# A change to a kernel

A Trainium2 kernel in raw Bass. Each change is traced through the code before it is run; then its result is given, and at the end why.

## The inputs

From the reference program:

~~~python
D_MODEL = 1024
BATCH = 1
SEQ = 256
DEPTH = 2
DEC_BATCH = 8
DEC_SEQ = 1
PAST_LEN = 1024
PAGE_SIZE = 128
N_A_LAYERS = DEPTH // 2
N_B_LAYERS = DEPTH - N_A_LAYERS
CHUNK = 128
GATE_WIDTH = 2 * D_MODEL
N_GATE_GROUPS = 8
GROUP_WIDTH = GATE_WIDTH // N_GATE_GROUPS
HEAD_DIM = 128
N_HEADS = D_MODEL // HEAD_DIM
ROT_DIM = HEAD_DIM // 4
ROPE_THETA = 500000.0
MOBA_BLOCK = 256
MOBA_TOPK = 3
Q_BLOCK = 64
N_EXPERT_GROUPS = 4
EXPERTS_PER_GROUP = 4
N_EXPERTS = N_EXPERT_GROUPS * EXPERTS_PER_GROUP
EXPERT_TOPK = 2
EXPERT_FF = D_MODEL // 2
EPS = 1e-6
kernel_name = 'hybrid_gmlp_moba_hmoe_step'
~~~

The reference program's inputs, by name, type and shape:

~~~text
x_prompt: float32 [1, 256, 1024]
x_sample: float32 [8, 1, 1024]
cache_k: float32 [80, 128, 8, 128]
cache_v: float32 [80, 128, 8, 128]
page_table: int32 [8, 8]
a_norm_g: float32 [1, 1024]
a_w_in: float32 [1, 1024, 4096]
a_ln_g: float32 [1, 2048]
a_ln_b: float32 [1, 2048]
a_w_s: float32 [1, 8, 128, 128]
a_b_s: float32 [1, 8, 128]
a_w_out: float32 [1, 2048, 1024]
kv_norm_g: float32 [1024]
w_kv: float32 [1024, 2048]
k_norm_g: float32 [128]
b_norm_g: float32 [1, 1024]
b_w_q: float32 [1, 1024, 1024]
q_norm_g: float32 [1, 128]
b_w_o: float32 [1, 1024, 1024]
moe_norm_g: float32 [2, 1024]
moe_w_rg: float32 [2, 1024, 4]
moe_b_rg: float32 [2, 4]
moe_w_re: float32 [2, 1024, 16]
moe_b_re: float32 [2, 16]
moe_w_gate: float32 [2, 16, 1024, 512]
moe_w_up: float32 [2, 16, 1024, 512]
moe_w_down: float32 [2, 16, 512, 1024]
~~~

## The kernel

This version passes the check below. Parts that the changes do not touch are left out, as marked.

~~~python
from contextlib import ExitStack
import concourse.bass as bass
from concourse import mybir
F32, I32 = mybir.dt.float32, mybir.dt.int32
ACT, ALU, AX = mybir.ActivationFunctionType, mybir.AluOpType, mybir.AxisListType
P = 128
D = 1024
KT = D // P
NP_TOK, NS = 256, 8
T = NP_TOK + NS
TILES = [(0, P), (P, P), (2 * P, NS)]
GW = 2 * D
CT = GW // P
NG = 8
H, HD = 8, 128
ROT = HD // 4
# ... lines 17 to 19 left out
NPAGE, PAGE, NBLK = 8, 128, 4
CAP = 64
LIMIT = CAP
# ... lines 23 to 28 stand in the diff
    at, off = {}, 0
    for name, n in [("ident", P), ("ones", P), ("earlier", P), ("causal", 3 * P), ("iota", CAP), ("rot", ROT),
                    ("cos", T), ("sin", T), ("pick", 2 * NBLK), ("first", EPG), ("blk", NBLK), ("valid", 3)]:
# ... lines 32 to 34 left out
def constants():
# ... lines 36 to 49 left out
    half = ROT // 2
# ... lines 51 to 69 left out
class Chain:
    def __init__(self, eng, sem):
        self.eng, self.sem, self.base, self.n = eng, sem, 0, 0
    def ran(self, ins):
        self.n += 1
        return ins.then_inc(self.sem, 1)
    def wait(self):
        self.eng.wait_ge(self.sem, self.base + self.n)
    def link(self, ins):
        self.ran(ins)
        self.wait()
def wait_for(eng, sem, n):
    if not isinstance(n, int) or n > 0:
        eng.wait_ge(sem, n)
def bc(ap, shape):
    return ap.to_broadcast(list(shape))
def program(nc, a, o):
    ctx = ExitStack()
    with ctx:
        def sb(name, shape, dt=F32):
            return ctx.enter_context(nc.sbuf_tensor(name, list(shape), dt))
        def sem(name):
            return ctx.enter_context(nc.semaphore(name))
        W = sb("ring", [P, 8, SLOT])
        xT = sb("xT", [P, KT, T])
# ... lines 95 to 99 left out
        ident, ones, earlier = const("ident"), const("ones"), const("earlier")
        gains = sb("gains", [P, 5, KT])
        G_A, G_M, G_KV, G_B = 0, 1, 3, 4
        hgain = sb("hgain", [P, 2])
# ... lines 104 to 107 left out
        rstd = sb("rstd", [P, T])
# ... lines 109 to 112 left out
        def region(off, *shape):
            n = 1
            for s in shape:
                n *= s
            assert off + n <= ARENA, (off, n)
            v = A[:, off:off + n]
            if len(shape) == 1:
                return v
            names = "abc"[:len(shape)]
            return v.rearrange(f"p ({' '.join(names)}) -> p {' '.join(names)}", **dict(zip(names, shape)))
# ... lines 123 to 170 left out
        hk, hq = region(0, KT, T), region(2112, KT, T)
        kq = region(4224, 2 * H, T)
        krows = region(8448, 3, D)
        vrows = region(11520, 3, D)
        sqB = region(8448, KT, T)
        sqh = region(14592, 2, T)
# ... lines 177 to 187 stand in the diff
        mx3, rs3, ri3 = region(9600, 2), region(9602, 2), region(9604, 2)
        sc = region(9608, 2, NPAGE + 1, H)
        pe4 = region(9752, 2, NPAGE + 1, 32)
        ov = region(10328, 512)
        gsum, eqb, drop = region(10840, NBLK, H), region(10872, NBLK, H), region(10904, NBLK, H)
        mnb, vmb, pmx, mall, rsum, den, rden, tmp8 = (region(10936 + 8 * i, H) for i in range(8))
        dg = region(11000, H)
# ... lines 195 to 200 stand in the diff
        V_SLOT = [4, 0, 2, 4, 2, 4, 2, 4]
        filled, before = [0] * 8, {}
        def stage(name, first, slots=2, each=16, times=1):
# ... lines 204 to 223 left out
        full = [sem(f"full{s}") for s in range(8)]
        def arrived(eng, name, slot, nth=1, each=16):
            eng.wait_ge(full[slot], before[name][slot] + each * nth)
        c_load, x_load, g_load, page_load = sem("c_load"), sem("x_load"), sem("g_load"), sem("page_load")
        ga_load, ws_load = sem("ga_load"), sem("ws_load")
        eps_set, wr_made, ws_masked = sem("eps_set"), sem("wr_made"), sem("ws_masked")
        ws_turned, ws_kept, d8_made = sem("ws_turned"), sem("ws_kept"), sem("d8_made")
        x_turned, x_kept = sem("x_turned"), sem("x_kept")
        sq_made, ss_out, rms_made, rstd_made, h_made = (sem(n) for n in
                                                        ["sq_made", "ss_out", "rms_made", "rstd_made", "h_made"])
        v_out, v_gelu, v_turned, v_kept = sem("v_out"), sem("v_gelu"), sem("v_turned"), sem("v_kept")
        mv_made, vsd_made, ln_load, ln_used, ln_done = (sem(n) for n in
# ... lines 236 to 242 stand in the diff
            return [sem(f"{name}{l}") for l in L2]
        lgT_out, lgT_made, lg_out, hr_out, hr_kept = (sem(n) for n in ["lgT_out", "lgT_made", "lg_out", "hr_out", "hr_kept"])
        soft_in, soft_out, chose_made, rank_out, many_set, moe_done = (sem(n) for n in [
# ... lines 246 to 251 left out
            "dr_lo", "dr_hi", "sT_out", "sT_made", "y_out", "y_added"])
        gb_made, gcol_out, gcol_made, gD_out, sD_made, hD_made, yD_out, yD_added = (pair_of(n) for n in [
            "gb_made", "gcol_out", "gcol_made", "gD_out", "sD_made", "hD_made", "yD_out", "yD_added"])
# ... lines 255 to 266 stand in the diff
        y_turned, yr_made = sem("y_turned"), sem("yr_made")
        block = ctx.enter_context(nc.Block())
        def w_rows(ap, k):
            return ap.rearrange("(p k) n -> p k n", k=k)
        def slot(s, k):
            return W[:, s, :].rearrange("p (k n) -> p k n", k=k)
        @block.sync
        def _(sp):
            sp.dma_start(xr[:, 0:2, :], a["x_prompt"][0].rearrange("(t p) d -> p t d", p=P)).then_inc(x_load, 16)
            sp.dma_start(xr[0:NS, 2, :], a["x_sample"].rearrange("b s d -> (b s) d")).then_inc(x_load, 16)
            w_in = w_rows(a["a_w_in"][0], KT)
            for q in range(4):
                sp.dma_start(slot(q, 2), w_in[:, 2 * q:2 * q + 2, GW:2 * GW]).then_inc(full[q], 16)
            for q in range(4):
                sp.dma_start(slot(4 + q, 2), w_in[:, 2 * q:2 * q + 2, 0:GW]).then_inc(full[4 + q], 16)
            w_out = a["a_w_out"][0].rearrange("(c p) n -> p c n", p=P)
            sp.wait_ge(v_out, CT)
            for q in range(4):
                sp.dma_start(slot(q, 4), w_out[:, 4 * q:4 * q + 4, :]).then_inc(full[q], 16)
            def experts(layer):
# ... lines 287 to 289 left out
                def load_gate(i):
                    first = GATE0[layer] if isinstance(i, int) and i == 0 else GATE[layer]
                    for e in range(2):
                        sp.dma_start(W[:, first + e, :], gate[bass.ds(2 * i + e, 1)].rearrange("e p n -> (e p) n"))\
                            .then_inc(full[first + e], 16)
                def load_up(i):
                    for e in range(2):
                        sp.dma_start(W[:, UP[layer] + e, :], up[bass.ds(2 * i + e, 1)].rearrange("e p n -> (e p) n"))\
                            .then_inc(full[UP[layer] + e], 16)
                def load_down(i):
                    for e in range(2):
                        sp.dma_start(slot(DOWN[layer] + e, FT),
                                     down[bass.ds(2 * i + e, 1)].rearrange("e p f n -> (e p) f n"))\
# ... lines 303 to 309 stand in the diff
                else:
                    sp.wait_ge(pv_out, NS)
                load_down(0)
                if layer == 1:
                    sp.wait_ge(wo_out, KT)
                load_gate(1)
                sp.wait_ge(up_out[layer], 1)
                load_up(1)
                sp.wait_ge(down_out[layer], 1)
                load_down(1)
                with sp.Fori(2, NPAIR) as i:
                    sp.wait_ge(gate_out[layer], i)
                    load_gate(i)
                    sp.wait_ge(up_out[layer], i)
                    load_up(i)
                    sp.wait_ge(down_out[layer], i)
                    load_down(i)
            sp.wait_ge(u_out, CT)
            experts(0)
            def load_square(w, first):
                for q in range(2):
                    sp.dma_start(slot(first + q, 4), w[:, 4 * q:4 * q + 4, :]).then_inc(full[first + q], 16)
            w_kv = w_rows(a["w_kv"], KT)
            load_square(w_kv[:, :, 0:D], W_K)
            sp.wait_ge(gate_out[0], NPAIR)
            load_square(w_rows(a["b_w_q"][0], KT), W_Q)
            sp.wait_ge(up_out[0], NPAIR)
            load_square(w_kv[:, :, D:2 * D], W_V)
            sp.wait_ge(page_load, 16)
            def load_pages(pool, s, first):
                for g in range(NPAGE):
                    page = sp.value_load(pages[0:1, s * NPAGE + g:s * NPAGE + g + 1],
                                         min_val=0, max_val=pool.shape[0] - 1)
                    sp.dma_start(W[:, first + g // 4, (g % 4) * D:(g % 4 + 1) * D],
# ... lines 344 to 358 stand in the diff
            experts(1)
            sp.wait_ge(stored, 16 * 7)
            sp.wait_ge(k_stored, 16 * 2)
        @block.gpsimd
        def _(pool):
# ... lines 364 to 367 left out
            for l in L2:
                for src, lo, n in ((raw_g[l], 0, NGRP), (raw_e[l], NGRP, NE)):
                    nc.gpsimd.tensor_copy(wr[:, l, :, lo:lo + n], src).then_inc(wr_made, 1)
# ... lines 371 to 381 left out
            def moe(l):
# ... lines 383 to 386 left out
                with pool.Else():
                    def weigh(i):
# ... lines 389 to 393 left out
                        nc.gpsimd.tensor_tensor(ghot, hot, bc(gates[:, :, bass.ds(2 * i, 2)].unsqueeze(3),
                                                              [P, 3, 2, CAP]), ALU.mult).then_inc(ghot_made[l], 1)
# ... lines 396 to 398 left out
                pool.nop()
            moe(0)
# ... lines 401 to 407 stand in the diff
                pool.dma_start(o[kname + "_sample"].rearrange("b s h d -> (b s) (h d)"),
                               rows[0:NS, 2, :]).then_inc(s_, 16)
                if kname == "k":
                    pool.wait_ge(k_stored, 32)
                    nc.gpsimd.memset(pe4, 0.0).then_inc(pad_set, 1)
            moe(1)
            for t, (t0, n) in enumerate(TILES):
                pool.wait_ge(yr_made, 2 * (t + 1))
                dst = o["y_prompt"][0, t0:t0 + n, :] if t < 2 else o["y_sample"].rearrange("b s d -> (b s) d")
                pool.dma_start(dst, yr[0:n, t, :]).then_inc(stored, 16)
        @block.scalar
        def _(act):
            act.dma_start(C[:, :], a["consts"]).then_inc(c_load, 16)
            act.dma_start(gains[:, G_A, :], a["a_norm_g"][0].rearrange("(p k) -> p k", k=KT)).then_inc(ga_load, 16)
            act.wait_ge(eps_set, 1)
            def square_and_root(n, sq, ready, base):
                for k in range(KT):
                    act.wait_ge(ready, base + k + 1)
                    nc.scalar.activation(sq[:, k, :], xT[:, k, :], ACT.Square).then_inc(sq_made, 1)
# ... lines 427 to 432 left out
            for i, g in ((G_M, a["moe_norm_g"][0]), (G_M + 1, a["moe_norm_g"][1]), (G_KV, a["kv_norm_g"]),
                         (G_B, a["b_norm_g"][0])):
                act.dma_start(gains[:, i, :], g.rearrange("(p k) -> p k", k=KT)).then_inc(g_load, 16)
            act.dma_start(hgain[:, 0:1], a["k_norm_g"].rearrange("(p k) -> p k", k=1)).then_inc(g_load, 16)
            act.dma_start(hgain[:, 1:2], a["q_norm_g"][0].rearrange("(p k) -> p k", k=1)).then_inc(g_load, 16)
# ... lines 438 to 451 left out
            nc.scalar.activation(vrstd, mv[:, :, 1], ACT.Sqrt, bias=eps[:, 0:1]).then_inc(vsd_made, 1)
# ... lines 453 to 455 left out
            def moe(l):
                act.wait_ge(lgT_out, l + 1)
                act.wait_ge(g_load, 16 * SMALL_LOADS)
                nc.scalar.activation(lgT[0:NGRP + NE, :], PB[3][0:NGRP + NE, 0:T], ACT.Identity,
                                     bias=rbias[:, l:l + 1]).then_inc(lgT_made, 1)
                for i in range(6):
                    t, half = divmod(i, 2)
# ... lines 463 to 467 left out
                nc.scalar.activation(ex, ex, ACT.Exp).then_inc(soft_out, 1)
                act.wait_ge(soft_in, 2 * l + 2)
                nc.scalar.activation(e2, e2, ACT.Exp).then_inc(soft_out, 1)
# ... lines 471 to 481 left out
                with act.Else():
# ... lines 483 to 486 left out
                    def pair(i, last):
# ... lines 488 to 495 left out
                        nc.scalar.activation(dr[:, 0:512], PB[4][:, :], ACT.Copy).then_inc(dr_lo[l], 1)
# ... lines 497 to 505 left out
            def rows_copy(g, rows):
                for t, (_, n) in enumerate(TILES):
                    act.wait_ge(rows_out, g + 1)
                    nc.scalar.activation(rows[0:n, t, 512 * (g % 2):512 * (g % 2 + 1)], PB[4 + t][0:n, :], ACT.Copy)\
                        .then_inc(rows_kept, 1)
            for g in range(2 * H + 1):
                if g < 2 * H:
# ... lines 513 to 519 stand in the diff
                        act.wait_ge(kq_normed, g - 1)
                    nc.scalar.activation(rmh, PB[2][:, 0:T], ACT.Sqrt, bias=eps[:, 0:1], scale=1.0 / HD)\
# ... lines 522 to 561 stand in the diff
        @block.tensor
        def _(pe):
            mm, tr = nc.tensor.matmul, nc.tensor.transpose
            pe.wait_ge(c_load, 16)
            pe.wait_ge(x_load, 32)
            def sum_square(n, sq, k):
                pe.wait_ge(sq_made, KT * n + k + 1)
                last = mm(PB[2][:, 0:T], ones, sq[:, k, :], start=(k == 0), stop=(k == KT - 1))
# ... lines 570 to 581 left out
            def turn_mixing():
# ... lines 583 to 588 left out
                mm(PB[2][0:NS, 0:NG], ones[0:1, 0:NS], wsr[0:1, :, 0], start=True, stop=True).then_inc(ws_turned, 1)
# ... lines 590 to 600 left out
            def half_of_w_in(name, base, out, gelu, after):
                for j in range(CT):
                    if j >= 2:
                        pe.wait_ge(gelu, j - 1)
                    for k in range(KT):
                        if j == 0:
                            pe.wait_ge(h_made, k + 1)
# ... lines 608 to 650 left out
            def moe(l, n_norm, h_count):
# ... lines 652 to 661 left out
                def rows(i):
                    t, half = divmod(i, 2)
                    t0, n = TILES[t]
                    if i >= 4:
                        pe.wait_ge(hr_kept, 6 * l + i - 3)
                    for q in range(4):
                        last = tr(PB[4 + i % 4][0:n, q * P:(q + 1) * P], hT[:, 4 * half + q, t0:t0 + n], ident)
                    last.then_inc(hr_out, 1)
# ... lines 670 to 725 left out
                with pe.Else():
# ... lines 727 to 747 left out
                    def pair(i, first, last_pair):
# ... lines 749 to 781 left out
                        for f in range(FT):
                            for half in range(2):
                                for e in range(2):
                                    last = mm(PB[4 + half][64 * e:64 * e + 64, :], heT[:, f, CAP * e:CAP * (e + 1)],
                                              slot(down[0] + e, FT)[:, f, 512 * half:512 * (half + 1)],
# ... lines 787 to 795 left out
                    if l == 0:
                        sum_square(2, sqB, KT - 2)
# ... lines 798 to 817 stand in the diff
                            w, h = slot(W_K + k // 4, 4)[:, k % 4, g * HD:(g + 1) * HD], hk
                        else:
# ... lines 820 to 826 stand in the diff
                    if g >= 2:
                        pe.wait_ge(kq_rms, g - 1)
                    mm(PB[2][:, 0:T], ones, sqh[:, (g - 1) % 2, :], start=True, stop=True).then_inc(kq_ss, 1)
                if 2 <= g < 2 * H + 2:
                    pe.wait_ge(kq_normed, g - 1)
                    if g >= 3:
                        pe.wait_ge(kq_made, g - 2)
# ... lines 834 to 898 stand in the diff
                    v_slot = V_SLOT[s - 1]
                    if s >= 2:
                        pe.wait_ge(ov_made, s - 1)
                    for g in range(NPAGE):
                        if g % 4 == 0:
                            arrived(pe, f"V{s - 1}", v_slot + g // 4, each=64)
                        for half in range(2):
                            q = 2 * (g % 2) + half
                            last = mm(PB[4][32 * q:32 * q + 32, :], pe4[:, c, g, :],
# ... lines 908 to 928 stand in the diff
                for h in range(H):
                    if j == 0 and h % 4 == 0:
                        arrived(pe, "w_o", W_O + h // 4)
                    last = mm(PB[j % 2][:, 0:T], slot(W_O + h // 4, 4)[:, h % 4, j:D:KT], aT[:, h, :],
# ... lines 933 to 940 left out
            for i in range(6):
                t, half = divmod(i, 2)
                t0, n = TILES[t]
# ... lines 944 to 949 left out
        def _(dve):
# ... lines 951 to 955 left out
            for k in range(KT):
                dve.wait_ge(x_turned, k + 1)
                v.tensor_copy(xT[:, k, :], PB[k % 2][:, 0:T]).then_inc(x_kept, 1)
            dve.wait_ge(ga_load, 16)
            def normed(n, targets):
                dve.wait_ge(rms_made, n + 1)
                v.reciprocal(rstd[:, :], rms[:, :]).then_inc(rstd_made, 1)
                dve.wait_ge(rstd_made, n + 1)
                for dst, g in targets:
                    for k in range(KT):
                        v.scalar_tensor_tensor(out=dst[:, k, :], in0=xT[:, k, :], scalar=gains[:, g, k:k + 1],
                                               in1=rstd[:, :], op0=ALU.mult, op1=ALU.mult).then_inc(h_made, 1)
            dve.wait_ge(x_kept, KT)
            normed(0, [(hT, G_A)])
            def keep_mixing():
                for half, bank in ((0, PB[3]), (1, PB[7])):
                    dve.wait_ge(ws_turned, half + 1)
# ... lines 973 to 976 left out
                v.tensor_tensor(d8[0:NS], bc(ident[0:NS, 0:NS].unsqueeze(1), [NS, NG, NS]),
                                bc(w00[0:NS].unsqueeze(2), [NS, NG, NS]), ALU.mult).then_inc(d8_made, 1)
                dve.wait_ge(g_load, 16 * SMALL_LOADS)
                v.tensor_copy(b00[0:1], bc(bs[0:1, :, 0:1], [1, NG, NS])).then_inc(d8_made, 1)
# ... lines 981 to 994 left out
            for b in range(4):
                dve.wait_ge(ln_load, 32 * (b + 1))
                for t, (_, n) in enumerate(TILES):
                    part = vr[0:n, t, 512 * b:512 * (b + 1)]
                    ran(v.tensor_scalar(part, part, mv[0:n, t, 0:1], vrstd[0:n, t:t + 1], ALU.subtract, ALU.mult))
                settle()
                for i, op in ((0, ALU.mult), (1, ALU.add)):
                    for t, (_, n) in enumerate(TILES):
                        part = vr[0:n, t, 512 * b:512 * (b + 1)]
# ... lines 1004 to 1015 left out
            def moe(l):
# ... lines 1017 to 1070 left out
                with dve.If(flag > LIMIT):
                    own_steps = Chain(dve, vecD[l])
                    dve.wait_ge(hr_kept, 6 * l + 6)
                    def all_tokens(i):
                        own_steps.base, own_steps.n = i * (2 * FT), 0
                        for e in range(2):
# ... lines 1077 to 1083 left out
                            for f in range(FT):
                                dve.wait_ge(sD_made[l], i * (2 * FT) + e * FT + f + 1)
                                own_steps.link(v.tensor_tensor(heD[:, f, :], sgD, PB[2 + f % 2][:, 0:T], ALU.mult))
                                v.tensor_tensor(heD[:, f, :], heD[:, f, :], gcol, ALU.mult).then_inc(hD_made[l], 1)
# ... lines 1088 to 1096 left out
                    v.sem_inc(moe_done, KT)
                with dve.Else():
# ... lines 1099 to 1105 left out
                    def add_y(i):
                        for j in range(KT):
                            dve.wait_ge(y_out[l], i * KT + j + 1)
                            v.tensor_tensor(xT[:, j, :], xT[:, j, :], PB[6 + j % 2][:, 0:T], ALU.add).then_inc(
                                moe_done if isinstance(i, int) and i == NPAIR - 1 else y_added[l], 1)
                    def pair(i, first, last):
                        dve.wait_ge(silu_made[l], i + 1)
                        dve.wait_ge(up_out[l], i + 1)
                        v.tensor_tensor(he, sg, PB[3][:, :], ALU.mult).then_inc(he_made[l], 1)
# ... lines 1115 to 1134 left out
                    pair(NPAIR - 1, False, True)
                    add_y(NPAIR - 1)
                dve.nop()
# ... lines 1138 to 1152 stand in the diff
                    ran(v.tensor_tensor(turned[0:ROT, :], PB[3][0:ROT, 0:T], const("sin")[0:ROT, :], ALU.mult))
                    link(v.tensor_tensor(rot, rot, const("cos")[0:ROT, :], ALU.mult))
                    v.tensor_tensor(rot, rot, turned[0:ROT, :], ALU.add).then_inc(kq_made, 1)
                    dve.wait_ge(kq_made, g)
            v.tensor_tensor(ownp, kq[:, 0:H, NP_TOK:T], kq[:, H:2 * H, NP_TOK:T], ALU.mult).then_inc(own_in, 1)
            dve.wait_ge(own_out, 1)
# ... lines 1159 to 1191 stand in the diff
                    link(v.tensor_reduce(gsum, PB[3][:, 64:128].rearrange("p (b g h) -> p b h g", b=NBLK, g=2),
                                         AX.X, ALU.add))
                    link(v.tensor_reduce(mnb, gsum.rearrange("p b h -> p h b"), AX.X, ALU.min))
                    link(v.tensor_tensor(eqb, gsum, bc(mnb.unsqueeze(1), [P, NBLK, H]), ALU.is_equal))
                    link(v.tensor_tensor(eqb, eqb, bc(const("blk").unsqueeze(2), [P, NBLK, H]), ALU.mult))
                    link(v.tensor_reduce(vmb, eqb.rearrange("p b h -> p h b"), AX.X, ALU.max))
                    link(v.tensor_tensor(drop, eqb, bc(vmb.unsqueeze(1), [P, NBLK, H]), ALU.is_equal))
                    for g in range(2):
                        half = scp.rearrange("p (b g) h -> p b g h", g=2)[:, :, g, :]
                        ran(v.scalar_tensor_tensor(out=half, in0=drop, scalar=NEG, in1=half, op0=ALU.mult, op1=ALU.add))
                    settle()
                    v.tensor_reduce(pmx, scp.rearrange("p g h -> p h g"), AX.X, ALU.max).then_inc(pm_made, 1)
                def maxima():
                    dve.wait_ge(pm_turned, s)
                    link(v.tensor_reduce(hm[0:H, :], PB[5][0:H, 128:256], AX.X, ALU.max))
                    v.tensor_scalar(dg[0:H, :], ident[0:H, 0:H], hm[0:H, 0:1], None, ALU.mult).then_inc(dg_made, 1)
                def shift():
                    dve.wait_ge(mb_out, s)
                    mine = own[:, :, s - 1]
                    link(v.tensor_tensor(mall, PB[3][:, 256:264], mine, ALU.max))
                    ran(v.tensor_tensor(sc[:, c, NPAGE, :], mine, mall, ALU.subtract))
# ... lines 1213 to 1220 stand in the diff
                    settle()
                    v.sem_inc(ps_norm, 1)
                def row_sums():
                    dve.wait_ge(se_made, s)
                    v.tensor_reduce(rsum, pe4[:, c, 0:NPAGE, 0:H].rearrange("p g h -> p h g"), AX.X, ALU.add)\
                        .then_inc(rs_made, 1)
                def denominators():
# ... lines 1228 to 1249 stand in the diff
            dve.wait_ge(wo_added, KT)
            normed(3, [(hT, G_M + 1)])
            moe(1)
            for i in range(6):
                t, half = divmod(i, 2)
                n = TILES[t][1]
                dve.wait_ge(y_turned, i + 1)
                v.tensor_copy(yr[0:n, t, :].rearrange("q (p k) -> q k p", k=KT)[:, 4 * half:4 * half + 4, :],
# ... lines 1258 to 1276 left out
~~~

## The check

Each version is built for the chip and then run in the instruction-level simulator with its race detector on. The run must end, and the outputs must be finite and agree with the reference within bounds. A version can fail by a data race, a semaphore race, a deadlock, NaN or inf, wrong values, a read of memory that it has not written, or a refusal by the build. The simulator fills memory that was never written with NaN and refuses most reads of bytes that still belong to an earlier tile.

## Change 1, to the kernel above

~~~diff
--- before.py
+++ after.py
@@ -23,6 +23,8 @@
 EPS = 1e-6
 SCALE = HD ** -0.5
 NEG = -1e30
+V_STEPS = 4
+PER_STEP = H // V_STEPS
 SMALL_LOADS = 15
 SLOT = 4096
 def const_layout():
@@ -177,11 +179,12 @@
         rmh = region(15120, T)
         rsh = region(15384, T)
         turned = region(15648, T)
-        vTh = region(2112, 2, T)
-        vTs = region(2640, H, NS)
-        aT = region(0, H, T)
-        own = region(2704, H, NS)
-        ownp = region(2768, H, NS)
+        vTh = region(14592, 2, T)
+        vTs = region(15384, H, NS)
+        own = region(15448, H, NS)
+        ownp = region(15512, H, NS)
+        own_w = region(15576, H, NS)
+        aT = region(2112, H, T)
         s3 = region(8448, 3 * P)
         p3 = region(8832, 3 * P)
         pT3 = region(9216, 3 * P)
@@ -195,6 +198,8 @@
         hm = region(11008, 1)
         yr = region(2112, 3, D)
         PB = [ctx.enter_context(nc.psum_tensor(f"bank{i}", [P, 512], F32)) for i in range(8)]
+        def acc(g):
+            return PB[(0, 1, 7)[g % 3]]
         GATE0, GATE, UP, DOWN = (4, 2), (2, 6), (6, 0), (0, 4)
         W_K, W_Q, W_V, W_O = 4, 2, 6, 6
         K_SLOT = [0, 2, 4, 0, 6, 0, 6, 0]
@@ -236,7 +241,7 @@
                                                         ["mv_made", "vsd_made", "ln_load", "ln_used", "ln_done"])
         u_out, u_gelu, mix_out, um_made = sem("u_out"), sem("u_gelu"), sem("mix_out"), sem("um_made")
         a_out, a_added = sem("a_out"), sem("a_added")
-        vec, v_rows_out = sem("vector_steps"), sem("v_rows_out")
+        vec, v_rows_out, vec_own = sem("vector_steps"), sem("v_rows_out"), sem("own_weights_made")
         stored = sem("stored")
         L2 = range(2)
         def pair_of(name):
@@ -255,12 +260,13 @@
         vecD = pair_of("vector_steps_all")
         kq_out, kq_sq, kq_ss, kq_rms, kq_normed, kq_rot, kq_made = (sem(n) for n in [
             "kq_out", "kq_sq", "kq_ss", "kq_rms", "kq_normed", "kq_rot", "kq_made"])
-        vp_out, vp_kept, rows_out, rows_kept = (sem(n) for n in ["vp_out", "vp_kept", "rows_out", "rows_kept"])
+        vp_out, vp_kept, rows_out, rows_kept, v_rows_kept = (
+            sem(n) for n in ["vp_out", "vp_kept", "rows_out", "rows_kept", "v_rows_kept"])
         own_in, own_out, own_made, k_stored, pad_set = (sem(n) for n in ["own_in", "own_out", "own_made", "k_stored", "pad_set"])
         ps_out, ps_max, ps_exp, ps_norm, pT_out, pT_made, po_out, po_kept = (sem(n) for n in [
             "ps_out", "ps_max", "ps_exp", "ps_norm", "pT_out", "pT_made", "po_out", "po_kept"])
-        qb_out, k_used, s_made, gs_out, pm_made, pm_turned, dg_made, mb_out, sc_made, se_made, rs_made, den_out = (
-            sem(n) for n in ["qb_out", "k_used", "s_made", "gs_out", "pm_made", "pm_turned", "dg_made", "mb_out",
+        qb_out, s_made, gs_out, pm_made, pm_turned, dg_made, mb_out, sc_made, se_made, rs_made, den_out = (
+            sem(n) for n in ["qb_out", "s_made", "gs_out", "pm_made", "pm_turned", "dg_made", "mb_out",
                              "sc_made", "se_made", "rs_made", "den_out"])
         pv_out, ov_made, o_out, att_made = sem("pv_out"), sem("ov_made"), sem("o_out"), sem("att_made")
         wo_out, wo_added = sem("wo_out"), sem("wo_added")
@@ -303,7 +309,7 @@
                             .then_inc(full[DOWN[layer] + e], 16)
                 load_gate(0)
                 if layer == 1:
-                    sp.wait_ge(k_used, 2 * NS)
+                    sp.wait_ge(s_made, 2 * NS)
                 load_up(0)
                 if layer == 0:
                     sp.wait_ge(a_out, KT)
@@ -344,15 +350,15 @@
                                  pool[bass.ds(page, 1)].rearrange("a p h d -> (a p) (h d)"))\
                         .then_inc(full[first + g // 4], 16)
             keys_free = [(down_out[0], NPAIR), (kq_out, 2 * H), (pv_out, 1), (pv_out, 2),
-                         (vp_out, H), (k_used, 2 * 4), (k_used, 2 * 5), (k_used, 2 * 6)]
-            values_free = [(kq_out, H), (k_used, 2 * 1), (k_used, 2 * 2), (k_used, 2 * 3),
+                         (vp_out, H), (s_made, 2 * 4), (s_made, 2 * 5), (s_made, 2 * 6)]
+            values_free = [(kq_out, H), (s_made, 2 * 1), (s_made, 2 * 2), (s_made, 2 * 3),
                            (pv_out, 3), (pv_out, 4), (pv_out, 5), (pv_out, 6)]
             for s in range(NS):
                 sp.wait_ge(*keys_free[s])
                 load_pages(a["cache_k"], s, K_SLOT[s])
                 sp.wait_ge(*values_free[s])
                 load_pages(a["cache_v"], s, V_SLOT[s])
-            sp.wait_ge(k_used, 2 * (NS - 1))
+            sp.wait_ge(s_made, 2 * (NS - 1))
             w_o = a["b_w_o"][0].rearrange("(h p) n -> p h n", p=P)
             load_square(w_o, W_O)
             sp.wait_ge(pv_out, NS - 1)
@@ -401,7 +407,7 @@
             nc.gpsimd.wait_ge(rows_kept, 6)
             for rows, kname in ((krows, "k"), (vrows, "v")):
                 if kname == "v":
-                    pool.wait_ge(rows_kept, 12)
+                    pool.wait_ge(v_rows_kept, 2 * H)
                 s_ = k_stored if kname == "k" else stored
                 pool.dma_start(o[kname + "_prompt"][0].rearrange("(t p) h d -> p t (h d)", p=P),
                                rows[:, 0:2, :]).then_inc(s_, 16)
@@ -513,7 +519,7 @@
                     act.wait_ge(kq_out, g + 1)
                     if g >= 2:
                         act.wait_ge(kq_ss, g - 1)
-                    nc.scalar.activation(sqh[:, g % 2, :], PB[g % 2][:, 0:T], ACT.Square).then_inc(kq_sq, 1)
+                    nc.scalar.activation(sqh[:, g % 2, :], acc(g)[:, 0:T], ACT.Square).then_inc(kq_sq, 1)
                 if g >= 1:
                     act.wait_ge(kq_ss, g)
                     if g >= 2:
@@ -522,40 +528,59 @@
                         .then_inc(kq_rms, 1)
                 if g - 4 in (3, 7):
                     rows_copy((g - 4) // 4, krows)
-            for v in range(H):
-                act.wait_ge(vp_out, v + 1)
-                if v >= 2:
-                    act.wait_ge(rows_out, 2)
-                    act.wait_ge(v_rows_out, v - 1)
-                nc.scalar.activation(vTh[:, v % 2, :], PB[v % 2][:, 0:T], ACT.Copy).then_inc(vp_kept, 1)
-                nc.scalar.activation(vTs[:, v, :], PB[v % 2][:, NP_TOK:T], ACT.Copy).then_inc(vp_kept, 1)
-                if v % 4 == 0 and v:
-                    rows_copy(2 + v // 4 - 1, vrows)
-            rows_copy(3, vrows)
+            def exp_prompt(h):
+                act.wait_ge(ps_max, h + 1)
+                for q, (lo, n) in enumerate(((0, P), (P, 2 * P))):
+                    nc.scalar.activation(p3[:, lo:lo + n], s3[:, lo:lo + n], ACT.Exp, bias=mx3[:, q:q + 1],
+                                         scale=SCALE, accum_out=rs3[:, q:q + 1]).then_inc(ps_exp, 1)
+            def keep_pT(h):
+                act.wait_ge(pT_out, h + 1)
+                if h:
+                    act.wait_ge(po_out, h)
+                nc.scalar.activation(pT3, PB[1][:, 0:3 * P], ACT.Copy).then_inc(pT_made, 1)
+            def keep_po(h):
+                act.wait_ge(po_out, h + 1)
+                nc.scalar.activation(aT[:, h, 0:NP_TOK], PB[2][:, 0:NP_TOK], ACT.Copy).then_inc(po_kept, 1)
+            def keep_v(h):
+                act.wait_ge(vp_out, h + 1)
+                if h >= 2:
+                    act.wait_ge(v_rows_out, h - 1)
+                nc.scalar.activation(vTh[:, h % 2, :], PB[h % 2][:, 0:T], ACT.Copy).then_inc(vp_kept, 1)
+                nc.scalar.activation(vTs[:, h, :], PB[h % 2][:, NP_TOK:T], ACT.Copy).then_inc(vp_kept, 1)
+            def keep_v_rows(h):
+                act.wait_ge(v_rows_out, h + 1)
+                nc.scalar.activation(vrows[:, 0:2, h * HD:(h + 1) * HD],
+                                     PB[2][:, 0:2 * P].rearrange("p (t d) -> p t d", t=2), ACT.Copy)\
+                    .then_inc(v_rows_kept, 1)
+                nc.scalar.activation(vrows[0:NS, 2, h * HD:(h + 1) * HD], PB[2][0:NS, 2 * P:3 * P], ACT.Copy)\
+                    .then_inc(v_rows_kept, 1)
             act.wait_ge(pad_set, 1)
             for s in range(NS + 1):
-                if s < NS:
-                    act.wait_ge(ps_max, s + 1)
-                    for q, (lo, n) in enumerate(((0, P), (P, 2 * P))):
-                        nc.scalar.activation(p3[:, lo:lo + n], s3[:, lo:lo + n], ACT.Exp, bias=mx3[:, q:q + 1],
-                                             scale=SCALE, accum_out=rs3[:, q:q + 1]).then_inc(ps_exp, 1)
+                prompt = V_STEPS <= s < NS
+                h = PER_STEP * (s - V_STEPS)
+                if prompt:
+                    exp_prompt(h)
                 if s >= 1:
                     c = (s - 1) % 2
                     act.wait_ge(sc_made, s)
                     nc.scalar.activation(pe4[:, c, :, 0:H], sc[:, c, :, :], ACT.Exp, scale=SCALE).then_inc(se_made, 1)
-                if s < NS:
-                    act.wait_ge(pT_out, s + 1)
-                    nc.scalar.activation(pT3, PB[1][:, 0:3 * P], ACT.Copy).then_inc(pT_made, 1)
+                if prompt:
+                    keep_pT(h)
+                    exp_prompt(h + 1)
                 if s >= 1:
                     act.wait_ge(pv_out, s)
                     if s >= 2:
                         act.wait_ge(o_out, s - 1)
                     nc.scalar.activation(ov, PB[4][:, :], ACT.Copy).then_inc(ov_made, 1)
-                if s < NS:
-                    act.wait_ge(po_out, s + 1)
-                    if s == 0:
-                        act.wait_ge(vp_out, H)
-                    nc.scalar.activation(aT[:, s, 0:NP_TOK], PB[2][:, 0:NP_TOK], ACT.Copy).then_inc(po_kept, 1)
+                if prompt:
+                    keep_po(h)
+                    keep_pT(h + 1)
+                    keep_po(h + 1)
+                if s < V_STEPS:
+                    for v in range(PER_STEP * s, PER_STEP * (s + 1)):
+                        keep_v(v)
+                    for v in range(PER_STEP * s, PER_STEP * (s + 1)):
+                        keep_v_rows(v)
             act.wait_ge(stored, 64)
             square_and_root(3, sqM, wo_added, 0)
             moe(1)
@@ -798,20 +823,20 @@
                         sum_square(2, sqB, KT - 1)
                 pe.nop()
             moe(0, 1, 2 * KT)
-            pe.wait_ge(h_made, 4 * KT)
-            def rows(g, src, group_first_wait):
+            def rows(g, src):
                 if g % 4 == 0 and g:
                     pe.wait_ge(rows_kept, 3 * (g // 4))
                 for t, (t0, n) in enumerate(TILES):
                     last = tr(PB[4 + t][0:n, (g % 4) * P:(g % 4 + 1) * P], src[:, t0:t0 + n], ident)
                 if g % 4 == 3:
                     last.then_inc(rows_out, 1)
-                return last
             for g in range(2 * H + 3):
                 if g < 2 * H:
-                    if g >= 2:
-                        pe.wait_ge(kq_normed, g - 1)
+                    if g >= 3:
+                        pe.wait_ge(kq_normed, g - 2)
                     for k in range(KT):
+                        if g % H == 0:
+                            pe.wait_ge(h_made, (3 if g else 2) * KT + k + 1)
                         if g < H:
                             if g == 0 and k % 4 == 0:
                                 arrived(pe, "w_k", W_K + k // 4)
@@ -820,7 +845,7 @@
                             if g == H and k % 4 == 0:
                                 arrived(pe, "w_q", W_Q + k // 4)
                             w, h = slot(W_Q + k // 4, 4)[:, k % 4, (g - H) * HD:(g - H + 1) * HD], hq
-                        last = mm(PB[g % 2][:, 0:T], w, h[:, k, :], start=(k == 0), stop=(k == KT - 1))
+                        last = mm(acc(g)[:, 0:T], w, h[:, k, :], start=(k == 0), stop=(k == KT - 1))
                     last.then_inc(kq_out, 1)
                 if 1 <= g <= 2 * H:
                     pe.wait_ge(kq_sq, g)
@@ -834,65 +859,79 @@
                     mm(PB[3][0:ROT, 0:T], const("rot"), kq[:, g - 2, :], start=True, stop=True).then_inc(kq_rot, 1)
                 if 3 <= g < H + 3:
                     pe.wait_ge(kq_made, g - 2)
-                    rows(g - 3, kq[:, g - 3, :], None)
-            for v in range(H + 1):
-                if v < H:
-                    if v >= 2:
-                        pe.wait_ge(vp_kept, 2 * (v - 1))
-                    for k in range(KT):
-                        if v == 0 and k % 4 == 0:
-                            arrived(pe, "w_v", W_V + k // 4)
-                        last = mm(PB[v % 2][:, 0:T], slot(W_V + k // 4, 4)[:, k % 4, v * HD:(v + 1) * HD], hk[:, k, :],
-                                  start=(k == 0), stop=(k == KT - 1))
-                    last.then_inc(vp_out, 1)
-                if v >= 1:
-                    pe.wait_ge(vp_kept, 2 * v - 1)
-                    g = H + v - 1
-                    if g % 4 == 0:
-                        pe.wait_ge(rows_kept, 3 * (g // 4))
-                    for t, (t0, n) in enumerate(TILES):
-                        last = tr(PB[4 + t][0:n, (g % 4) * P:(g % 4 + 1) * P], vTh[:, (v - 1) % 2, t0:t0 + n], ident)
-                    last.then_inc(v_rows_out, 1)
-                    if g % 4 == 3:
-                        pe.wait_ge(v_rows_out, v)
-                        pe.sem_inc(rows_out, 1)
+                    rows(g - 3, kq[:, g - 3, :])
             pe.wait_ge(own_in, 1)
             mm(PB[3][:, 0:H * NS], ones, ownp.rearrange("p h s -> p (h s)"), start=True, stop=True).then_inc(own_out, 1)
-            pe.wait_ge(vp_kept, 2 * H)
-            pe.wait_ge(rows_kept, 12)
+            pe.wait_ge(kq_normed, 2 * H)
+            pe.wait_ge(rows_kept, 6)
             pe.wait_ge(own_made, 1)
+            def queries(s, half):
+                for h in range(4):
+                    last = mm(PB[6 + half][:, h * P:(h + 1) * P],
+                              bc(kq[:, H + 4 * half + h, NP_TOK + s:NP_TOK + s + 1], [P, P]), ident, start=True, stop=True)
+                last.then_inc(qb_out, 1)
+            def project_v(h):
+                if h >= 2:
+                    pe.wait_ge(vp_kept, 2 * (h - 1))
+                for k in range(KT):
+                    if h == 0 and k % 4 == 0:
+                        arrived(pe, "w_v", W_V + k // 4)
+                    last = mm(PB[h % 2][:, 0:T], slot(W_V + k // 4, 4)[:, k % 4, h * HD:(h + 1) * HD], hk[:, k, :],
+                              start=(k == 0), stop=(k == KT - 1))
+                last.then_inc(vp_out, 1)
+            def turn_v_head(h):
+                pe.wait_ge(vp_kept, 2 * h + 1)
+                if h:
+                    pe.wait_ge(v_rows_kept, 2 * h)
+                for t, (t0, n) in enumerate(TILES):
+                    last = tr(PB[2][0:n, t * P:(t + 1) * P], vTh[:, h % 2, t0:t0 + n], ident)
+                last.then_inc(v_rows_out, 1)
+            def prompt_logits(h):
+                if h == 0:
+                    pe.wait_ge(vp_kept, 2 * H)
+                else:
+                    pe.wait_ge(ps_max, h)
+                mm(PB[0][:, 0:P], kq[:, H + h, 0:P], kq[:, h, 0:P], start=True, stop=True)
+                mm(PB[0][:, P:3 * P], kq[:, H + h, P:2 * P], kq[:, h, 0:2 * P], start=True, stop=True).then_inc(ps_out, 1)
+            def prompt_turn(h):
+                pe.wait_ge(ps_norm, h + 1)
+                if h:
+                    pe.wait_ge(pT_made, h)
+                for b in range(3):
+                    last = tr(PB[1][:, b * P:(b + 1) * P], p3[:, b * P:(b + 1) * P], ident)
+                last.then_inc(pT_out, 1)
+            def prompt_values(h):
+                pe.wait_ge(pT_made, h + 1)
+                if h:
+                    pe.wait_ge(po_kept, h)
+                else:
+                    pe.wait_ge(v_rows_kept, 2 * H)
+                mm(PB[2][:, 0:2 * P], vrows[:, 0, h * HD:(h + 1) * HD], pT3[:, 0:2 * P], start=True, stop=False)
+                mm(PB[2][:, P:2 * P], vrows[:, 1, h * HD:(h + 1) * HD], pT3[:, 2 * P:3 * P], start=False, stop=True)\
+                    .then_inc(po_out, 1)
+            queries(0, 0)
             for s in range(NS + 1):
                 c = (s - 1) % 2
-                if s < NS:
-                    if s >= 1:
-                        pe.wait_ge(s_made, s)
-                    for h in range(H):
-                        last = mm(PB[6 + h // 4][:, (h % 4) * P:(h % 4 + 1) * P],
-                                  bc(kq[:, H + h, NP_TOK + s:NP_TOK + s + 1], [P, P]), ident, start=True, stop=True)
-                    last.then_inc(qb_out, 1)
+                prompt = V_STEPS <= s < NS
+                h = PER_STEP * (s - V_STEPS)
                 if s >= 1:
-                    pe.wait_ge(s_made, s)
+                    pe.wait_ge(s_made, 2 * s)
                     if s >= 2:
                         pe.wait_ge(att_made, s - 1)
                     mm(PB[3][:, 64:128], ones, sc[:, c, 0:NPAGE, :].rearrange("p g h -> p (g h)"), start=True, stop=True)\
                         .then_inc(gs_out, 1)
                 if s < NS:
-                    if s >= 1:
-                        pe.wait_ge(ps_max, s)
-                    mm(PB[0][:, 0:P], kq[:, H + s, 0:P], kq[:, s, 0:P], start=True, stop=True)
-                    mm(PB[0][:, P:3 * P], kq[:, H + s, P:2 * P], kq[:, s, 0:2 * P], start=True, stop=True).then_inc(ps_out, 1)
+                    queries(s, 1)
+                if prompt:
+                    prompt_logits(h)
                 if s >= 1:
                     pe.wait_ge(pm_made, s)
                     tr(PB[5][0:H, 128:256], pmx, ident).then_inc(pm_turned, 1)
                     pe.wait_ge(dg_made, s)
                     mm(PB[3][:, 256:264], ones[0:H, :], dg[0:H, :], start=True, stop=True).then_inc(mb_out, 1)
-                if s < NS:
-                    pe.wait_ge(ps_norm, s + 1)
-                    if s >= 1:
-                        pe.wait_ge(pT_made, s)
-                    for b in range(3):
-                        last = tr(PB[1][:, b * P:(b + 1) * P], p3[:, b * P:(b + 1) * P], ident)
-                    last.then_inc(pT_out, 1)
+                if prompt:
+                    prompt_turn(h)
+                    prompt_logits(h + 1)
                 if s >= 1:
                     pe.wait_ge(rs_made, s)
                     mm(PB[5][:, 264:272], ones, rsum, start=True, stop=True).then_inc(den_out, 1)
@@ -908,21 +947,29 @@
                                       W[:, v_slot + g // 4, (g % 4) * D + 512 * half:(g % 4) * D + 512 * (half + 1)],
                                       start=(g < 2), stop=(g >= NPAGE - 2), tile_position=(0, 32 * q))
                     last.then_inc(pv_out, 1)
-                if s < NS:
-                    pe.wait_ge(pT_made, s + 1)
-                    if s >= 1:
-                        pe.wait_ge(po_kept, s)
-                    mm(PB[2][:, 0:2 * P], vrows[:, 0, s * HD:(s + 1) * HD], pT3[:, 0:2 * P], start=True, stop=False)
-                    mm(PB[2][:, P:2 * P], vrows[:, 1, s * HD:(s + 1) * HD], pT3[:, 2 * P:3 * P], start=False, stop=True)\
-                        .then_inc(po_out, 1)
+                if prompt:
+                    prompt_values(h)
+                if s < V_STEPS:
+                    project_v(PER_STEP * s)
                 if s >= 1:
                     pe.wait_ge(ov_made, s)
                     for b in range(4):
                         last = mm(PB[3][:, 272 + b:272 + b + 5:4], ov[:, b * P:(b + 1) * P],
                                   const("pick").rearrange("p (b n) -> p b n", n=2)[:, b, :], start=True, stop=True)
                     last.then_inc(o_out, 1)
-            pe.wait_ge(att_made, NS)
-            pe.wait_ge(po_kept, NS)
+                if s < V_STEPS:
+                    for v in range(PER_STEP * s + 1, PER_STEP * (s + 1)):
+                        project_v(v)
+                    for v in range(PER_STEP * s, PER_STEP * (s + 1)):
+                        turn_v_head(v)
+                if s + 1 < NS:
+                    pe.wait_ge(s_made, 2 * s + 1)
+                    queries(s + 1, 0)
+                if prompt:
+                    prompt_turn(h + 1)
+                    prompt_values(h + 1)
+            pe.wait_ge(att_made, NS + 1)
+            pe.wait_ge(po_kept, H)
             for j in range(KT):
                 if j >= 2:
                     pe.wait_ge(wo_added, j - 1)
@@ -1138,15 +1185,18 @@
             normed(1, [(hT, G_M)])
             moe(0)
             dve.wait_ge(moe_done, KT)
-            normed(2, [(hk, G_KV), (hq, G_B)])
-            dve.wait_ge(sq_made, 3 * KT)
+            normed(2, [(hk, G_KV)])
             for g in range(2 * H + 2):
                 if g < 2 * H:
                     dve.wait_ge(kq_rms, g + 1)
                     link(v.reciprocal(rsh, rmh))
-                    v.scalar_tensor_tensor(out=kq[:, g, :], in0=PB[g % 2][:, 0:T], scalar=hgain[:, g // H:g // H + 1],
+                    v.scalar_tensor_tensor(out=kq[:, g, :], in0=acc(g)[:, 0:T], scalar=hgain[:, g // H:g // H + 1],
                                            in1=rsh, op0=ALU.mult, op1=ALU.mult).then_inc(kq_normed, 1)
                     dve.wait_ge(kq_normed, g + 1)
+                if g < KT // 2:
+                    for k in (2 * g, 2 * g + 1):
+                        v.scalar_tensor_tensor(out=hq[:, k, :], in0=xT[:, k, :], scalar=gains[:, G_B, k:k + 1],
+                                               in1=rstd[:, :], op0=ALU.mult, op1=ALU.mult).then_inc(h_made, 1)
                 if g >= 1 and g <= 2 * H:
                     dve.wait_ge(kq_rot, g)
                     rot = kq[0:ROT, g - 1, :]
@@ -1159,33 +1209,32 @@
             v.tensor_copy(own.rearrange("p h s -> p (h s)"), PB[3][:, 0:H * NS]).then_inc(own_made, 1)
             dve.wait_ge(own_made, 1)
             dve.wait_ge(pad_set, 1)
-            def keys(s, g):
+            def keys(s, half, g):
                 c = s % 2
                 k_slot = K_SLOT[s] + g // 4
-                if g % 4 == 0:
+                if g == 0:
+                    dve.wait_ge(qb_out, 2 * s + half + 1)
+                if g % 4 == 0 and half == 0:
                     arrived(dve, f"K{s}", k_slot, each=64)
-                for h in range(H):
+                for i in range(4):
+                    h = 4 * half + i
                     kb = W[:, k_slot, (g % 4) * D + h * HD:(g % 4) * D + (h + 1) * HD]
-                    last = v.tensor_tensor_reduce(kb, kb, PB[6 + h // 4][:, (h % 4) * P:(h % 4 + 1) * P], 1.0, 0.0,
+                    last = v.tensor_tensor_reduce(kb, kb, PB[6 + half][:, i * P:(i + 1) * P], 1.0, 0.0,
                                                   ALU.mult, ALU.add, sc[:, c, g, h:h + 1])
-                if g == 3:
-                    last.then_inc(k_used, 1)
                 if g == NPAGE - 1:
-                    last.then_inc(k_used, 1)
-                    dve.wait_ge(k_used, 2 * (s + 1))
-                    v.sem_inc(s_made, 1)
+                    last.then_inc(s_made, 1)
             for s in range(NS + 1):
                 c = (s - 1) % 2
                 scp = sc[:, c, 0:NPAGE, :]
-                def prompt_max():
-                    dve.wait_ge(ps_out, s + 1)
-                    if s:
-                        dve.wait_ge(ps_exp, 2 * s)
+                def prompt_max(h):
+                    dve.wait_ge(ps_out, h + 1)
+                    if h:
+                        dve.wait_ge(ps_exp, 2 * h)
                     link(v.tensor_tensor(s3, PB[0][:, 0:3 * P], const("causal"), ALU.add))
                     ran(v.tensor_reduce(mx3[:, 0:1], s3[:, 0:P], AX.X, ALU.max))
                     link(v.tensor_reduce(mx3[:, 1:2], s3[:, P:3 * P], AX.X, ALU.max))
-                    if s:
-                        dve.wait_ge(pT_out, s)
+                    if h:
+                        dve.wait_ge(pT_out, h)
                     v.tensor_scalar(mx3, mx3, -SCALE, None, ALU.mult).then_inc(ps_max, 1)
                 def blocks():
                     dve.wait_ge(gs_out, s)
@@ -1213,8 +1262,8 @@
                     ran(v.tensor_tensor(scp, scp, bc(mall.unsqueeze(1), [P, NPAGE, H]), ALU.subtract))
                     settle()
                     v.sem_inc(sc_made, 1)
-                def prompt_norm():
-                    dve.wait_ge(ps_exp, 2 * (s + 1))
+                def prompt_norm(h):
+                    dve.wait_ge(ps_exp, 2 * (h + 1))
                     link(v.reciprocal(ri3, rs3))
                     ran(v.tensor_scalar(p3[:, 0:P], p3[:, 0:P], ri3[:, 0:1], None, ALU.mult))
                     ran(v.tensor_scalar(p3[:, P:3 * P], p3[:, P:3 * P], ri3[:, 1:2], None, ALU.mult))
@@ -1228,22 +1277,29 @@
                     dve.wait_ge(den_out, s)
                     link(v.tensor_tensor(den, PB[5][:, 264:272], pe4[:, c, NPAGE, 0:H], ALU.add))
                     link(v.reciprocal(rden, den))
-                    link(v.tensor_tensor(tmp8, vTs[:, :, s - 1], pe4[:, c, NPAGE, 0:H], ALU.mult))
+                    v.tensor_tensor(own_w[:, :, s - 1], rden, pe4[:, c, NPAGE, 0:H], ALU.mult).then_inc(vec_own, 1)
                 def result():
                     dve.wait_ge(o_out, s)
-                    link(v.tensor_tensor(tmp8, tmp8, PB[3][:, 272:280], ALU.add))
-                    v.tensor_tensor(aT[:, :, NP_TOK + s - 1], tmp8, rden, ALU.mult).then_inc(att_made, 1)
-                    dve.wait_ge(att_made, s)
-                after = {0: [prompt_max] if s < NS else [], 1: [blocks], 2: [maxima], 3: [shift],
-                         4: [prompt_norm] if s < NS else [], 5: [row_sums], 6: [denominators], 7: [result]}
-                if s < NS:
-                    dve.wait_ge(qb_out, s + 1)
-                for g in range(NPAGE):
-                    if s < NS:
-                        keys(s, g)
-                    for part in after[g]:
-                        if part in (prompt_max, prompt_norm) or s >= 1:
-                            part()
+                    v.tensor_tensor(aT[:, :, NP_TOK + s - 1], rden, PB[3][:, 272:280], ALU.mult).then_inc(att_made, 1)
+                h = PER_STEP * (s - V_STEPS)
+                after = {(0, 0): blocks, (0, 2): maxima, (0, 4): shift, (0, 6): row_sums, (1, 0): denominators,
+                         (1, 6): result}
+                prompt_after = {(0, 1): (prompt_max, h), (0, 5): (prompt_norm, h),
+                                (1, 2): (prompt_max, h + 1), (1, 5): (prompt_norm, h + 1)}
+                for half in range(2):
+                    for g in range(NPAGE):
+                        if s < NS:
+                            keys(s, half, g)
+                        if s >= 1 and (half, g) in after:
+                            after[half, g]()
+                        if V_STEPS <= s < NS and (half, g) in prompt_after:
+                            part, head = prompt_after[half, g]
+                            part(head)
+            dve.wait_ge(att_made, NS)
+            dve.wait_ge(vec_own, NS)
+            dve.wait_ge(vp_kept, 2 * H)
+            link(v.tensor_tensor(own_w, own_w, vTs, ALU.mult))
+            v.tensor_tensor(aT[:, :, NP_TOK:T], aT[:, :, NP_TOK:T], own_w, ALU.add).then_inc(att_made, 1)
             for j in range(KT):
                 dve.wait_ge(wo_out, j + 1)
                 v.tensor_tensor(xT[:, j, :], xT[:, j, :], PB[j % 2][:, 0:T], ALU.add).then_inc(wo_added, 1)
~~~

### Trace

1. Hunks, in order.
- Constants: V_STEPS=4, PER_STEP=2.
- Arena: vTh to 14592, vTs 15384, own 15448, ownp 15512, new own_w 15576, aT 2112.
- `acc(g)` rotates banks 0, 1, 7.
- Semaphores: `k_used` goes; `v_rows_kept` and `vec_own` come.
- SP waits become `s_made` at twice the sample number.
- Pool waits `v_rows_kept` 16.
- ACT: Square reads `acc(g)`; the V copies move into steps 0-3, prompt heads go two per step in 4-7.
- PE: `h_made` is waited per k; bank wait is `kq_normed, g - 2`; queries are split by half (banks 6, 7); V and prompt work become helpers; the closing waits change.
- DVE: hq is made inside the kq loop, `keys` by halves, own-token term added at the end.

2. Arena overlays. T=264. sqh is 14592-15120, exactly vTh. rsh is 15384-15648; vTs, own, ownp, own_w fill 15384-15640, short of `turned` at 15648. Does ACT write vTh or vTs early? It waits `vp_out`, which PE raises after `pe.wait_ge(kq_normed, 2 * H)`, so the last rsh read is done, and the last sqh read is an earlier PE matmul. DVE writes ownp after its own `kq_normed` wait. aT 2112-4224 is hq, last read by head 15's matmul before kq_out 16. hk at 0-2112 now lives through step 3 and nothing printed writes there.

3. Could sqM collide with aT? `square_and_root(3, sqM, wo_added, 0)` writes while PE still reads aT for later j. The sqM line is left out. The printed `act.wait_ge(stored, 64)` before it fits a buffer over vrows (11520-14592), but does not prove it. yr (2112-5184) is written only after moe(1), so it does not meet aT.

4. hq timing. `normed(2)` brings h_made to 24; DVE trips g=0..3 add two each, to 32. PE g=0 waits 17..24, g=8 waits 25..32. DVE g=0 needs kq_rms 1, which needs only hk, so no cycle. normed(3) still starts at 32. The removed sq_made wait is covered: rms_made 3 needs ss_out, which needs sq_made 24. The removed `h_made, 4 * KT` wait is replaced by 17, still after DVE's moe_done wait, so banks 0, 1, 2, 4-7 are drained of moe(0) and of the norm.

5. acc. PE g=3 writes bank 0, last holding g=0, waits kq_normed 1. g=15 writes bank 0 (g=12), waits 13. ACT's Square precedes kq_rms, which precedes DVE's read, so ACT and DVE never share the bank. PE g=1 waits kq_sq 1, ACT g=0; ACT g=1 squares after kq_out 2, already issued. kq_rms and rmh waits are unchanged. Closed.

6. Queries and keys. qb_out is 2s+1 after half 0 and 2s+2 after half 1; `dve.wait_ge(qb_out, 2 * s + half + 1)` matches. `queries(s,1)` overwrites bank 7 after s_made 2s; `queries(s+1,0)` overwrites bank 6 after 2s+1. For s=0, bank 6 is free by rows_kept 6 and bank 7 by kq_normed 16. DVE no longer waits for its own keys: does `blocks` read sc stale? It first waits gs_out s, and PE issued that after s_made 2s, so the sums have landed. keys(s) overwrites sc[s%2], last read by ACT in step s-1; `row_sums` there waited se_made s-1.

7. Slots. K3 in 0 waits pv_out 2 (V1). K4 in 6 waits vp_out 8, the last W_V read. K5 in 0 waits s_made 8 (K3), K6 waits 10 (K4), K7 waits 12 (K5). V1 waits 2, V2 4, V3 6; V0's release of slot 4 comes through K2's pv_out 1. w_o waits 14, up weights in slot 0 wait 16. Both halves precede an even count. SP is serial: K4 waits vp_out 8, reached by PE in step 3, which needs K3 half 0 and V2 at most. No cycle.

8. V steps. Step 0 on PE: project 0, project 1, turn 0, turn 1. ACT: keep 0, keep 1, rows 0, rows 1. Turn 1 waits v_rows_kept 2, given by rows 0. Step 1: project_v(2) waits vp_kept 2, then PE waits ov_made 1; ACT copies ov after pv_out 1, before keep_v(2). keep_v(2) waits v_rows_out 1. Step 3 ends at vp_kept 16, v_rows_kept 16. Bank 2's first transpose follows the last rms read. The two rows copies read [128,2,128] and [8,128], exactly what three transposes wrote. Pool, having set pad_set before its V wait, stores vrows after 16; ACT's pad_set wait is thus satisfiable.

9. Prompt step s=4, h=0. PE: gs, queries, logits 0 (vp_kept 16), pm turn, mb, turn 0 (ps_norm 1), logits 1 (ps_max 1), den, pv, values 0, o, queries, turn 1, values 1. DVE: blocks, max 0, maxima, shift, norm 0, row sums, denominators, max 1, norm 1, result. ACT: exp 0, pe4, pT 0, exp 1, ov, po 0, pT 1, po 1. Max 1 needs ps_out 2, ps_exp 2, pT_out 1, all issued earlier. Norm 1 needs ps_exp 4: ACT's exp 1 follows ps_max 2. Result needs o_out 4, whose ov_made 4 follows pv_out 4, issued before any wait on norm 1. Turn 1 needs ps_norm 2, which DVE gives before result. Closed.

10. Buffers in that order. exp 1 overwrites p3 and rs3 after ps_max 2, which waited pT_out 1 and followed norm 0. keep_pT(1) waits po_out 1 for pT3. Bank 0 is rewritten after ps_max, bank 1 after pT_made, bank 2 after po_kept. Step 7, h=6, gives ps_max 8 and po_kept 8. Step 8 has only the sample part.

11. Result. The removed `dve.wait_ge(att_made, s)` guarded reuse of rden. Step s+1's blocks waits gs_out s+1, issued after PE's att_made s, so rden is free. pe4 parity c returns two steps later. (tmp8+o)*rden became o*rden plus rden*exp*v, the same sum. own_w is read after vec_own 8, vTs after vp_kept 16, aT after att_made 8; the link orders the product before the add. PE waits att_made 9 and po_kept 8, which also clears banks 0 and 1. Bank 3's users gs, mb and o alternate with DVE through att_made, dg_made and ov_made.

12. Legality. New operands are fp32, start at partition 0, and Pool touches no PSUM. Semaphores grow by one net; the full total cannot be formed.

13. No printed line yields a fault. The riskiest new access is `queries(s + 1, 0)` into bank 6 while half 1 is being reduced; `pe.wait_ge(s_made, 2 * s + 1)` closes it. What stays open is the unseen place of sqM against the moved aT. The forecast is a pass.

Verdict before the run: it passes the check (chance of passing: 86 in 100).

### Result

The version passed the check.

## Why change 1 passed

A near version deadlocked:

~~~text
DeadlockException: Deadlock detected!
simulate(): machine quiescent with 15 timeline(s) still parked — deadlock:
  Core 0: ACT waits for PE, PE waits for DVE, DVE waits for ACT.
  The program has branches, so an instruction said to be still to come may never run.
  Core 0: ACT is stuck at I-2423 (EventSemaphore, just before kernel.py:522): kq_out (Sem211) is 8 and must be >= 9. PE I-4675 (Matmult, kernel.py:848) would add 1, but PE is stuck at it; 7 more instructions would add to it.
[cut]
~~~

From that version to this one:

~~~diff
--- before.py
+++ after.py
@@ -1194,7 +1194,8 @@
                                            in1=rsh, op0=ALU.mult, op1=ALU.mult).then_inc(kq_normed, 1)
                     dve.wait_ge(kq_normed, g + 1)
-                if g < KT:
-                    v.scalar_tensor_tensor(out=hq[:, g, :], in0=xT[:, g, :], scalar=gains[:, G_B, g:g + 1],
-                                           in1=rstd[:, :], op0=ALU.mult, op1=ALU.mult).then_inc(h_made, 1)
+                if g < KT // 2:
+                    for k in (2 * g, 2 * g + 1):
+                        v.scalar_tensor_tensor(out=hq[:, k, :], in0=xT[:, k, :], scalar=gains[:, G_B, k:k + 1],
+                                               in1=rstd[:, :], op0=ALU.mult, op1=ALU.mult).then_inc(h_made, 1)
                 if g >= 1 and g <= 2 * H:
                     dve.wait_ge(kq_rot, g)
~~~

The easiest place to break is the point where PE's trip 8 starts to need hq. `pe.wait_ge(h_made, (3 if g else 2) * KT + k + 1)` asks for 25 to 32 there. PE issues kq_ss 8 only after that projection. ACT's trip 8 first waits for kq_out 9, and only then produces kq_rms 8. DVE's trip 7 needs kq_rms 8. So every hq tile must be made in DVE trips 0 to 6.

`if g < KT // 2:` with `for k in (2 * g, 2 * g + 1):` makes two tiles a trip, so h_made goes from 24 to 32 in trip 3. Trip 3 needs kq_rms 4, whose sum PE issues in trip 4.

The near version made one tile a trip under `if g < KT:`. Trips 0 to 6 give 31, and the eighth tile falls in trip 7, behind kq_rms 8. Its message fits: ACT has kq_out 8 and needs 9, PE is stuck at the matmul that would add it, and PE, DVE and ACT form the ring. The message prints no h_made value; 31 is a count from the code.

The rule comes from the code: an increment must not depend on work that its waiter issues later in its own program order.

On a chip. No chip run of this version is shown, and a pass in the simulator leaves that open.

The trace in hindsight. The forecast was right. Step 4 decided it, with the right totals: "DVE trips g=0..3 add two each, to 32" against PE's 25 to 32 in trip 8. Its reason was thin. "DVE g=0 needs kq_rms 1, which needs only hk, so no cycle" tests the first tile pair only. Its premise holds for the near version too, which deadlocked, so "no cycle" does not follow from it. The last pair had to be tested: trip 3, kq_rms 4, PE trip 4. Step 13 named the bank 6 refill as the riskiest access and missed this ring. Step 3 left the place of sqM open, since its line is left out; the pass shows no clash there in the simulator. Step 4's sq_made argument also rests on a left-out ss_out line.

To carry over. When a producer's work is spread over the trips of a pipelined loop, find the trip that makes the last item and check that its own waits can be met by what the consumer issues before it waits for that item. Testing the first trip alone does not show this.
